# A change to a kernel

A Trainium2 kernel in Tile for eight cores. Each change is traced through the code before it is run; then its result is given, and at the end why.

## The reference

~~~python
import jax, jax.numpy as jnp
from jax import lax
import numpy as np
D_MODEL = 1024
BATCH = 1
SEQ = 512
DEPTH = 2
N_MIXERS = 2
CHUNK = 64
RMS_EPS = 1e-6
RWKV_HEAD = 64
RWKV_HEADS = D_MODEL // RWKV_HEAD
DECAY_LORA = max(32, int(round(1.8 * D_MODEL ** 0.5 / 32)) * 32)
A_LORA = max(32, int(round(1.8 * D_MODEL ** 0.5 / 32)) * 32)
GATE_LORA = max(32, int(round(0.6 * D_MODEL ** 0.8 / 32)) * 32)
GN_EPS = 64e-5
N_SHIFT_MIX = 6
SGU_BLOCK = 128
D_SGU = D_MODEL
SGU_GROUPS = 8
SGU_GROUP_DIM = D_SGU // SGU_GROUPS
LN_EPS = 1e-5
D_FF = -(-8 * D_MODEL // (3 * 256)) * 256
N_A = (DEPTH + 1) // N_MIXERS + (0 if N_MIXERS == 2 else 0)
N_B = DEPTH // N_MIXERS
kernel_name = "rwkv7_sgu_interleaved_sandwich_trunk"
def _rmsnorm(x, g):
    x32 = x.astype(jnp.float32)
    y = x32 * lax.rsqrt(jnp.mean(x32 * x32, axis=-1, keepdims=True) + RMS_EPS)
    return (y * g.astype(jnp.float32)).astype(x.dtype)
def _token_shift(x):
    return jnp.pad(x[:, :-1], ((0, 0), (1, 0), (0, 0)))
def _rwkv7_scan(r, w, k, v, a, b):
    B, T, H, N = r.shape
    def step(S, inp):
        r_t, w_t, k_t, v_t, a_t, b_t = inp
        sa = jnp.einsum('bhij,bhj->bhi', S, a_t)
        S = (S * w_t[:, :, None, :]
             + sa[..., None] * b_t[:, :, None, :]
             + v_t[..., None] * k_t[:, :, None, :])
        y = jnp.einsum('bhij,bhj->bhi', S, r_t)
        return S, y
    xs = tuple(jnp.moveaxis(t, 1, 0) for t in (r, w, k, v, a, b))
    S0 = jnp.zeros((B, H, N, N), jnp.float32)
    _, y = lax.scan(step, S0, xs)
    return jnp.moveaxis(y, 0, 1)
def _rwkv7_time_mix(x, mix, w_rkv, w0, w1, w2, a0, a1, a2, g1, g2,
                    k_k, k_a, r_k, gn_w, gn_b, w_o):
    B, T, D = x.shape
    H, N = RWKV_HEADS, RWKV_HEAD
    f32 = jnp.float32
    xx = _token_shift(x) - x
    xs = x[None] + xx[None] * mix[:, None, None, :]
    r, k, v = jnp.einsum('cbtd,cde->cbte', xs[:3], w_rkv)
    xw, xa, xg = xs[3], xs[4], xs[5]
    w_raw = (w0 + jnp.tanh(xw @ w1) @ w2).astype(f32)
    w_log = -jax.nn.softplus(-w_raw) - 0.5
    decay = jnp.exp(-jnp.exp(w_log))
    a = jax.nn.sigmoid(a0 + (xa @ a1) @ a2)
    g = jax.nn.sigmoid(xg @ g1) @ g2
    heads = lambda t: t.reshape(B, T, H, N).astype(f32)
    kk = heads(k * k_k)
    kk = kk / jnp.maximum(jnp.sqrt(jnp.sum(kk * kk, axis=-1, keepdims=True)), 1e-12)
    k = k * (1.0 + (a - 1.0) * k_a)
    r_h, k_h, v_h, a_h = heads(r), heads(k), heads(v), heads(a)
    y = _rwkv7_scan(r_h, decay.reshape(B, T, H, N), k_h, v_h, -kk, kk * a_h)
    mu = jnp.mean(y, axis=-1, keepdims=True)
    var = jnp.mean(jnp.square(y - mu), axis=-1, keepdims=True)
    y = (y - mu) * lax.rsqrt(var + GN_EPS)
    y = y * gn_w.reshape(H, N).astype(f32) + gn_b.reshape(H, N).astype(f32)
    y = y + jnp.sum(r_h * k_h * r_k.astype(f32), axis=-1, keepdims=True) * v_h
    y = y.reshape(B, T, D).astype(x.dtype)
    return (y * g) @ w_o
def _sgu_mixer(x, w_in, b_in, ln_w, ln_b, ws, bs, w_out):
    B, T, D = x.shape
    h = jax.nn.gelu(x @ w_in + b_in, approximate=False)
    u, v = jnp.split(h, 2, axis=-1)
    v32 = v.astype(jnp.float32)
    mu = jnp.mean(v32, axis=-1, keepdims=True)
    var = jnp.mean(jnp.square(v32 - mu), axis=-1, keepdims=True)
    v = ((v32 - mu) * lax.rsqrt(var + LN_EPS) * ln_w.astype(jnp.float32)
         + ln_b.astype(jnp.float32)).astype(x.dtype)
    n_blk = T // SGU_BLOCK
    vb = v.reshape(B, n_blk, SGU_BLOCK, SGU_GROUPS, SGU_GROUP_DIM)
    chunk_id = jnp.arange(SGU_BLOCK) // CHUNK
    mask = chunk_id[None, :] <= chunk_id[:, None]
    ws_m = jnp.where(mask[None], ws, jnp.zeros((), ws.dtype))
    s = jnp.einsum('gij,bnjgc->bnigc', ws_m, vb) + bs.T[None, None, :, :, None]
    s = s.reshape(B, T, D_SGU)
    return (u * s) @ w_out
def _swiglu(x, w_gate, w_up, w_down):
    return (jax.nn.silu(x @ w_gate) * (x @ w_up)) @ w_down
def setup_float32(seed: int = 0) -> dict:
    key = jax.random.key(0)
    ks = jax.random.split(key, 32)
    D = D_MODEL
    nrm = lambda k, shape, scale: jax.random.normal(k, shape, jnp.float32) * scale
    return {
        "x": nrm(ks[0], (BATCH, SEQ, D), 1.0),
        "norm_gains": 1.0 + nrm(ks[1], (DEPTH, 4, D), 0.1),
        "rwkv_mix": jax.random.uniform(ks[2], (N_A, N_SHIFT_MIX, D), jnp.float32),
        "rwkv_w_rkv": nrm(ks[3], (N_A, 3, D, D), D ** -0.5),
        "rwkv_w0": jax.random.uniform(ks[4], (N_A, D), jnp.float32, -6.5, -1.5),
        "rwkv_w1": nrm(ks[5], (N_A, D, DECAY_LORA), D ** -0.5),
        "rwkv_w2": nrm(ks[6], (N_A, DECAY_LORA, D), 0.5 * DECAY_LORA ** -0.5),
        "rwkv_a0": nrm(ks[7], (N_A, D), 0.1),
        "rwkv_a1": nrm(ks[8], (N_A, D, A_LORA), D ** -0.5),
        "rwkv_a2": nrm(ks[9], (N_A, A_LORA, D), 0.5 * A_LORA ** -0.5),
        "rwkv_g1": nrm(ks[10], (N_A, D, GATE_LORA), D ** -0.5),
        "rwkv_g2": nrm(ks[11], (N_A, GATE_LORA, D), GATE_LORA ** -0.5),
        "rwkv_k_k": 0.85 + nrm(ks[12], (N_A, D), 0.05),
        "rwkv_k_a": 1.0 + nrm(ks[13], (N_A, D), 0.05),
        "rwkv_r_k": -0.04 + nrm(ks[14], (N_A, RWKV_HEADS, RWKV_HEAD), 0.02),
        "rwkv_gn_w": 1.0 + nrm(ks[15], (N_A, D), 0.1),
        "rwkv_gn_b": nrm(ks[16], (N_A, D), 0.02),
        "rwkv_w_o": nrm(ks[17], (N_A, D, D), D ** -0.5),
        "sgu_w_in": nrm(ks[18], (N_B, D, 2 * D_SGU), D ** -0.5),
        "sgu_b_in": nrm(ks[19], (N_B, 2 * D_SGU), 0.02),
        "sgu_ln_w": 1.0 + nrm(ks[20], (N_B, D_SGU), 0.1),
        "sgu_ln_b": nrm(ks[21], (N_B, D_SGU), 0.02),
        "sgu_ws": nrm(ks[22], (N_B, SGU_GROUPS, SGU_BLOCK, SGU_BLOCK), SGU_BLOCK ** -0.5),
        "sgu_bs": 1.0 + nrm(ks[23], (N_B, SGU_GROUPS, SGU_BLOCK), 0.1),
        "sgu_w_out": nrm(ks[24], (N_B, D_SGU, D), D_SGU ** -0.5),
        "ffn_w_gate": nrm(ks[25], (DEPTH, D, D_FF), D ** -0.5),
        "ffn_w_up": nrm(ks[26], (DEPTH, D, D_FF), D ** -0.5),
        "ffn_w_down": nrm(ks[27], (DEPTH, D_FF, D), D_FF ** -0.5),
    }
def reference_float32(x, norm_gains,
              rwkv_mix, rwkv_w_rkv, rwkv_w0, rwkv_w1, rwkv_w2, rwkv_a0, rwkv_a1, rwkv_a2,
              rwkv_g1, rwkv_g2, rwkv_k_k, rwkv_k_a, rwkv_r_k, rwkv_gn_w, rwkv_gn_b, rwkv_w_o,
              sgu_w_in, sgu_b_in, sgu_ln_w, sgu_ln_b, sgu_ws, sgu_bs, sgu_w_out,
              ffn_w_gate, ffn_w_up, ffn_w_down):
    for i in range(DEPTH):
        j = i // N_MIXERS
        h = _rmsnorm(x, norm_gains[i, 0])
        if i % N_MIXERS == 0:
            h = _rwkv7_time_mix(h, rwkv_mix[j], rwkv_w_rkv[j], rwkv_w0[j], rwkv_w1[j],
                                rwkv_w2[j], rwkv_a0[j], rwkv_a1[j], rwkv_a2[j], rwkv_g1[j],
                                rwkv_g2[j], rwkv_k_k[j], rwkv_k_a[j], rwkv_r_k[j],
                                rwkv_gn_w[j], rwkv_gn_b[j], rwkv_w_o[j])
        else:
            h = _sgu_mixer(h, sgu_w_in[j], sgu_b_in[j], sgu_ln_w[j], sgu_ln_b[j],
                           sgu_ws[j], sgu_bs[j], sgu_w_out[j])
        x = x + _rmsnorm(h, norm_gains[i, 1])
        h = _rmsnorm(x, norm_gains[i, 2])
        h = _swiglu(h, ffn_w_gate[i], ffn_w_up[i], ffn_w_down[i])
        x = x + _rmsnorm(h, norm_gains[i, 3])
    return x
_drawn_inputs = setup_float32
def setup_float32(seed=0):
    import zlib
    import numpy as np
    out = dict(_drawn_inputs(seed))
    spreads = {}
    factors = {'rwkv_w1': 3.001,
     'rwkv_w2': 2.974,
     'rwkv_gn_b': 2.967,
     'sgu_b_in': 4.129,
     'sgu_ln_b': 7.808}
    for name, (base, spread) in spreads.items():
        noise = np.random.default_rng([zlib.crc32(name.encode()), seed]).standard_normal(out[name].shape)
        drawn = base * np.exp(spread * noise) if base else spread * noise
        out[name] = __import__('jax').numpy.asarray(drawn.astype(out[name].dtype))
    for name, factor in factors.items():
        out[name] = (out[name] * factor).astype(out[name].dtype)
    return out
def setup_inputs():
    return {k: jnp.asarray(v).astype(jnp.bfloat16) for k, v in setup_float32(0).items()}
def reference(**inputs):
    out = reference_float32(**{k: v.astype(jnp.float32) for k, v in inputs.items()})
    return jax.tree.map(lambda v: v.astype(jnp.bfloat16), out)
~~~

## The kernel

This version passes the check below. Parts that the changes do not touch are left out, as marked.

~~~python
import math
import ml_dtypes
import numpy as np
from concourse import mybir
import concourse.bass as bass
F32 = mybir.dt.float32
BF = mybir.dt.bfloat16
AF = mybir.ActivationFunctionType
OP = mybir.AluOpType
ALL = ("core_a", "core_b", "hbm")
GROUPS = [list(range(8))]
def input_shard_spec():
    return {
        "x": (None, ALL, None),
        "rwkv_w_rkv": (None, None, None, ALL),
        "rwkv_w0": (None, ALL),
        "rwkv_w2": (None, None, ALL),
        "rwkv_a0": (None, ALL),
        "rwkv_a2": (None, None, ALL),
        "rwkv_g2": (None, None, ALL),
        "rwkv_k_k": (None, ALL),
        "rwkv_k_a": (None, ALL),
# ... lines 23 to 33 left out
def kernel(tc, ins, outs):
    nc = tc.nc
    out = outs[0]
    V, S, PE, PL, SP = nc.vector, nc.scalar, nc.tensor, nc.gpsimd, nc.sync
    LAM = math.exp(-0.5)
    from contextlib import ExitStack
    with tc.sbuf_pool(name="sb", bufs=1) as pool, tc.psum_pool(name="ps", bufs=8) as pp, ExitStack() as es:
# ... lines 41 to 43 left out
        def sb(shape, dt=BF, name=None, tag=None):
            cnt[0] += 1
            name = name or f"t{cnt[0]}"
            return cur[0].tile(shape, dt, name=name, tag=tag or name)
        def keep(shape, dt=BF, name=None):
            return pool.tile(shape, dt, name=name)
        def ps(shape=(128, 512), dt=F32):
            cnt[0] += 1
            return pp.tile(list(shape), dt, name=f"ps{cnt[0]}", tag="ps")
        LNE, SIG, SIL, GEL = "natural_log_exp_and_others", "sigmoid_and_others", "silu_and_others", "gelu_and_others"
        SETOF = {AF.Ln: LNE, AF.Exp: LNE, AF.Sigmoid: SIG, AF.Tanh: SIG, AF.Silu: SIL, AF.Gelu: GEL}
        tstate = {"set": None, "last": None, "pre": None}
        def nosync(a, b, why):
            tc.add_manual_dep(a.ins, b.ins.name, mybir.DependencyInfo(mybir.DependencyClass.NoSync, mybir.DependencyReason.DATA), reason=why)
        def table(name):
            p_ = S.preload_act_table_set(name)
            for q_ in tstate["last"] or []:
                nosync(p_, q_, "table order")
            tstate.update(set=name, last=[p_], pre=p_)
        def act(o, i, f, **kw):
            if f in SETOF and SETOF[f] != tstate["set"]:
                table(SETOF[f])
            r_ = S.activation(o, i, f, **kw)
            if f in SETOF:
                nosync(r_, tstate["pre"], "table set")
                tstate["last"].append(r_)
            return r_
        sched = {mybir.EngineType.PE, mybir.EngineType.Activation, mybir.EngineType.DVE, mybir.EngineType.Pool}
        with tc.manual_schedule(engines=sched):
# ... lines 73 to 109 left out
            cen = sb([128, 128], name="cen")
# ... lines 111 to 113 left out
            cmask = sb([128, 256], name="cmask")
            V.memset(cmask[:], 1.0)
            V.memset(cmask[:].rearrange("p (c t) -> p c t", t=64)[:, :, 0:1], 0.0)
            epsg = sb([128, 1], F32, name="epsg")
            V.memset(epsg[:], 64e-5)
            epsl = keep([128, 1], F32, name="epsl")
            V.memset(epsl[:], 1e-5)
            kbias = sb([128, 1], F32, name="kbias")
            V.memset(kbias[:], 0.5 * 20 * math.log(2.0))
            tab = np.zeros((128, 10, 64), np.float32)
            t64 = np.arange(64)
            for li, b in enumerate([1, 2, 4, 8, 16, 32]):
                m_ = ((t64[:, None] // b) % 2 == 1) & (t64[None, :] // b == t64[:, None] // b - 1)
                tab[:, li, :] = np.tile(m_, (2, 1))
            tab[:, 0, :] *= -1.0
            tab[:, 6, :] = -np.tile(tab[0:64, 0, :].T, (2, 1))
            tab[:, 7, :] = -np.tile(t64[:, None] < t64[None, :], (2, 1)).astype(np.float32)
            tab[:, 8, :] = np.tile(t64[:, None] <= t64[None, :], (2, 1))
            tab[:, 9, :] = np.tile(np.eye(64), (2, 1))
            tabd = nc.inline_tensor(np.ascontiguousarray(tab.reshape(128, 640).astype(ml_dtypes.bfloat16)))
            lvm = sb([128, 10, 64], name="lvm")
# ... lines 135 to 149 left out
            PL.memset(wz[:], 0.0)
            def warm(n):
                pz_ = ps()
                for _ in range(n):
                    PE.matmul(pz_[:], lhsT=ones[:], rhs=wz[:], start=True, stop=True)
            def v3(ap):
                return ap.rearrange("p (k t) -> p k t", t=64)
            def square_of(z):
                sq = sb([128, 512])
                act(sq[:], z, AF.Square)
                return sq
# ... lines 161 to 177 left out
            def postnorm(z, xT, i, n):
# ... lines 179 to 186 left out
                return xn
            def gather(dst, dst_all, src, pat):
                with tc.collective(replica_groups=GROUPS, shared_outs=[dst_all], sems=1) as cc:
                    (recv,) = cc.sems
                    inc = cc.remote_dma_broadcast_einops(dst, src, remote_sem=recv, repeat=pat)
                    cc.wait_inc(recv, inc, acquire=[dst_all])
            def a2a(dst, src, pat):
                with tc.collective(replica_groups=GROUPS, shared_outs=[dst], sems=1) as cc:
                    (recv,) = cc.sems
                    inc = cc.remote_dma_broadcast_einops(dst, src, remote_sem=recv, rearrange=pat)
                    cc.wait_inc(recv, inc, acquire=[dst])
            pc = ps([128, 8, 14], BF)
            for k in range(8):
# ... lines 200 to 205 left out
            def gain(i, n):
                return cols[:, :, i * 4 + n].unsqueeze(2).to_broadcast([128, 8, 64])
# ... lines 208 to 211 left out
            table(SIG)
            def mix_of(eng, m):
                eng.tensor_tensor(um[m][:, :, 2:66], h0[:], mixB[:, m], OP.mult)
                eng.tensor_tensor(dm[m][:, :, 0:64], h0[:], um[m][:, :, 2:66], OP.subtract)
            xs, xa = {}, {}
            def xs_of(eng, m):
                mix_of(eng, m)
                xs[m] = sb([128, 8, 65], name=f"xs{m}")
                eng.tensor_tensor(xs[m][:], dm[m][:, :, 0:65], um[m][:, :, 1:66], OP.add)
                xa[m] = sb([128, 8, 8, 65], name=f"xa{m}")
            lh = sb([128, 3, 65], name="lh")
            lg = sb([128, 3, 8, 65], name="lg")
# ... lines 224 to 237 left out
            with tc.collective(replica_groups=GROUPS, shared_outs=[xa[1][:], lg[:], xa[0][:], xa[2][:]], sems=4) as cc:
                pend = []
                def send(dst, src, i, pat):
                    inc = cc.remote_dma_broadcast_einops(dst, src, remote_sem=cc.sems[i], repeat=pat)
                    pend.append((cc.sems[i], inc, dst))
# ... lines 243 to 250 left out
                for s_, inc, dst in pend:
                    cc.wait_inc(s_, inc, acquire=[dst])
            p = ps([128, 16], BF)
            PE.transpose(p[:], vrow[:], ident[0:16, 0:16])
            vc = keep([128, 16], F32, name="vc")
            act(vc[:], p[:], AF.Copy)
            w0, a0, k_k, k_a, gn_w, gn_b, ln_w, ln_b, r_k = [vc[:, i:i + 1] for i in range(9)]
            xT = keep([128, 512], F32, name="xT0")
            V.tensor_copy(xT[:], px[:])
            oka = sb([128, 1], F32, name="oka")
            V.tensor_scalar(oka[:], k_a, -1.0, 1.0, OP.mult, OP.add)
            blkrk = sb([128, 128], name="blkrk")
            V.tensor_scalar(blkrk[:], blk[:], r_k, None, OP.mult)
            def m3(m):
                return m.unsqueeze(1).to_broadcast([128, 4, 64])
            HR = [slice(0, 64), slice(64, 128)]
            G2 = range(2)
            def fix(eng, t):
                eng.tensor_tensor(t[:, :, 1:8, 0], t[:, :, 1:8, 0], t[:, :, 0:7, 64], OP.add)
            def proj(c, g):
                t = ps([128, 256])
                for k in range(8):
                    PE.matmul(t[:], lhsT=wr[:, c * 8 + k, :], rhs=xa[c][:, k, 4 * g:4 * g + 4, 0:64], start=(k == 0), stop=(k == 7))
                return t
            def f2(t):
                return t.rearrange("p c t -> p (c t)")
            pk, kkr, ksq, ssm = ([None] * 2 for _ in range(4))
            en, rn, kk, aen, At, Bt, ka, kp, Kt, rt, Rt, rk, pr, pv, vt = ([None] * 2 for _ in range(15))
            sg = [sb([128, 256], F32) for g in G2]
            ag = [sb([128, 256]) for g in G2]
            cs = [sb([128, 256], F32) for g in G2]
            def pairs(dst, lhs, rhs, start=True):
                for c in range(4):
                    for r in HR:
                        PE.matmul(dst[r, c, :], lhsT=lhs(r, c), rhs=rhs(r, c), start=start, stop=True, skip_group_check=not start)
            fix(V, xa[1])
            for g in G2:
                pk[g] = proj(1, g)
            fix(V, lg)
            lw_ = sb([64, 8, 64], name="lw_")
            act(lw_[:], lg[0:64, 0, :, 0:64], AF.Tanh)
            for g in G2:
                kkr[g] = sb([128, 256])
                V.tensor_scalar(kkr[g][:], pk[g][:], k_k, None, OP.mult)
                ksq[g] = sb([128, 256])
                V.tensor_tensor(ksq[g][:], kkr[g][:], kkr[g][:], OP.mult)
            pw_, pa_ = ps(), ps()
            PE.matmul(pw_[:], lhsT=wa2[0:64, :], rhs=lw_[:], start=True, stop=True)
            PE.matmul(pa_[:], lhsT=wa2[64:128, :], rhs=lg[64:128, 0, :, 0:64], start=True, stop=True)
            for g in G2:
# ... lines 301 to 304 left out
            for g in G2:
                pss = ps([128, 256])
                PE.matmul(pss[:], lhsT=blk[:], rhs=ksq[g][:], start=True, stop=True)
                ssm[g] = sb([128, 256], F32)
                V.tensor_scalar(ssm[g][:], pss[:], 1e-24, None, OP.max)
            for g in G2:
                V.tensor_tensor_scan(cs[g][:], cmask[:], sg[g][:], 0.0, OP.mult, OP.add)
            for g in G2:
                ka[g] = sb([128, 256])
                V.tensor_scalar(ka[g][:], ag[g][:], k_a, oka[:], OP.mult, OP.add)
                kp[g] = sb([128, 256])
                V.tensor_tensor(kp[g][:], pk[g][:], ka[g][:], OP.mult)
            fix(PL, xa[0])
            for g in G2:
                pr[g] = proj(0, g)
                act(ssm[g][:], ssm[g][:], AF.Ln, scale=float(2 ** 20))
                rn[g] = sb([128, 256])
                act(rn[g][:], ssm[g][:], AF.Exp, scale=-0.5, bias=kbias[:])
                en[g] = sb([128, 256])
                act(en[g][:], cs[g][:], AF.Exp, scale=LAM)
                act(ep[g][:, :, 1:65], v3(cs[g][:]), AF.Exp, scale=-LAM)
                kk[g] = sb([128, 256])
                V.tensor_tensor(kk[g][:], kkr[g][:], rn[g][:], OP.mult)
                aen[g] = sb([128, 256])
                V.tensor_tensor(aen[g][:], ag[g][:], en[g][:], OP.mult)
                Bt[g] = sb([128, 4, 64])
                V.tensor_tensor(f2(Bt[g][:]), kk[g][:], aen[g][:], OP.mult)
                At[g] = sb([128, 4, 64])
                V.tensor_tensor(At[g][:], v3(kk[g][:]), ep[g][:, :, 0:64], OP.mult)
            gh = sb([128, 2, 8, 64], name="gh")
            for g in G2:
                rt[g] = sb([128, 256])
                act(rt[g][:], pr[g][:], AF.Copy)
            act(gh[:, 0], lg[:, 1, :, 0:64], AF.Sigmoid)
            act(gh[0:32, 1], lg[0:32, 2, :, 0:64], AF.Sigmoid)
            table(LNE)
            LT = [sb([128, 4, 64]) for g in G2]
            X, XT, pX, pXT, pLT, pz, Z = ([None] * 2 for _ in range(7))
            dg, MT, QT, KD, VV, RA, RU, BD, PT = ([sb([128, 4, 64], name=f"{n}{g}") for g in G2]
                                                  for n in ("dg", "MT", "QT", "KD", "VV", "RA", "RU", "BD", "PT"))
            for g in G2:
                pL, pLT[g] = ps([128, 4, 64]), ps([128, 4, 64])
                pairs(pLT[g], lambda r, c: Bt[g][r, c, :], lambda r, c: At[g][r, c, :])
                pairs(pL, lambda r, c: At[g][r, c, :], lambda r, c: Bt[g][r, c, :])
                V.tensor_tensor(LT[g][:], pLT[g][:], m3(lvm[:, 7, :]), OP.mult)
                X[g] = sb([128, 4, 64], name=f"X0_{g}")
                XT[g] = sb([128, 4, 64], name=f"XT0_{g}")
                V.tensor_tensor(X[g][:], pL[:], m3(lvm[:, 0, :]), OP.mult)
                V.tensor_tensor(X[g][:], X[g][:], m3(id64), OP.add)
                PL.tensor_tensor(dg[g][:], ep[g][:, :, 64:65].to_broadcast([128, 4, 64]), m3(id64), OP.mult)
                V.tensor_tensor(XT[g][:], LT[g][:], m3(lvm[:, 6, :]), OP.mult)
                V.tensor_tensor(XT[g][:], XT[g][:], m3(id64), OP.add)
            fix(PL, xa[2])
            def evac(dst, lhs, rhs, mask=None):
                pt = ps([128, 4, 64])
                pairs(pt, lhs, rhs)
                if mask is None:
                    act(dst[:], pt[:], AF.Copy)
                else:
                    V.tensor_tensor(dst[:], pt[:], m3(lvm[:, mask, :]), OP.mult)
            def f_kr(g):
                Kt[g] = sb([128, 4, 64])
                V.tensor_tensor(f2(Kt[g][:]), kp[g][:], en[g][:], OP.mult)
                Rt[g] = sb([128, 4, 64])
                V.tensor_tensor(Rt[g][:], v3(rt[g][:]), ep[g][:, :, 1:65], OP.mult)
                rk[g] = sb([128, 256])
                PL.tensor_tensor(rk[g][:], rt[g][:], kp[g][:], OP.mult)
            def f_v(g):
                pv[g] = proj(2, g)
                vt[g] = sb([128, 4, 64])
                act(f2(vt[g][:]), pv[g][:], AF.Copy)
            def f_ra(g):
                evac(RA[g], lambda r, c: At[g][r, c, :], lambda r, c: nid[r, r])
            def f_mt(g):
                evac(MT[g], lambda r, c: Kt[g][r, c, :], lambda r, c: At[g][r, c, :], 7)
            def f_vv(g):
                evac(VV[g], lambda r, c: vt[g][r, c, :], lambda r, c: cen[r, r])
            def f_bd(g):
                evac(BD[g], lambda r, c: Bt[g][r, c, :], lambda r, c: dg[g][r, c, :])
            def f_kd(g):
                evac(KD[g], lambda r, c: Kt[g][r, c, :], lambda r, c: dg[g][r, c, :])
            def f_pt(g):
                evac(PT[g], lambda r, c: Bt[g][r, c, :], lambda r, c: Rt[g][r, c, :], 8)
            def f_qt(g):
                evac(QT[g], lambda r, c: Kt[g][r, c, :], lambda r, c: Rt[g][r, c, :], 8)
            def f_ru(g):
                evac(RU[g], lambda r, c: MT[g][r, c, :], lambda r, c: VV[g][r, c, :])
            gg = sb([128, 512])
            gb = sb([128, 512])
            gw = sb([128, 512])
            def f_gg(g):
                pg = ps([128, 256])
                o = slice(g * 256, g * 256 + 256)
                PE.matmul(pg[:], lhsT=g2[:, 0, :], rhs=gh[:, 0, 4 * g:4 * g + 4, :], start=True, stop=False)
                PE.matmul(pg[:], lhsT=g2[0:32, 1, :], rhs=gh[0:32, 1, 4 * g:4 * g + 4, :], start=False, stop=True)
                act(gg[:, o], pg[:], AF.Copy)
            def f_gb(g):
                pb = ps([128, 256])
                o = slice(g * 256, g * 256 + 256)
                PE.matmul(pb[:], lhsT=blkrk[:], rhs=rk[g][:], start=True, stop=True)
                V.tensor_tensor(gb[:, o], pb[:], f2(vt[g][:]), OP.mult)
                PL.tensor_scalar(gb[:, o], gb[:, o], gn_b, None, OP.add)
                PL.tensor_tensor(gb[:, o], gb[:, o], gg[:, o], OP.mult)
                PL.tensor_scalar(gw[:, o], gg[:, o], gn_w, None, OP.mult)
            fills = {1: ([f_kr, f_ra], [f_v]), 2: ([f_mt, f_gg], [f_kd, f_pt]), 3: ([f_vv], [f_bd, f_gb]), 4: ([f_ru], [f_qt]), 5: ([], [])}
            for li in range(1, 6):
                for g in G2:
                    pz[g] = ps([128, 4, 64])
                    Z[g] = sb([128, 4, 64], name=f"Z{li}_{g}")
                    pairs(pz[g], lambda r, c: LT[g][r, c, :], lambda r, c: X[g][r, c, :])
                    if li == 1:
                        pX[g], pXT[g] = ps([128, 4, 64]), ps([128, 4, 64])
                        PE.matmul(f2(pX[g][:]), lhsT=ident[:], rhs=f2(X[g][:]), start=True, stop=True, skip_group_check=True)
                        PE.matmul(f2(pXT[g][:]), lhsT=ident[:], rhs=f2(XT[g][:]), start=True, stop=True, skip_group_check=True)
                for g in G2:
                    V.tensor_tensor(Z[g][:], pz[g][:], m3(lvm[:, li, :]), OP.mult)
                for f in fills[li][0]:
                    for g in G2:
                        f(g)
                for g in G2:
                    XTo = XT[g]
                    if li < 5:
                        pairs(pX[g], lambda r, c: XTo[r, c, :], lambda r, c: Z[g][r, c, :], start=False)
                        X[g] = sb([128, 4, 64], name=f"X{li}_{g}")
                        act(X[g][:], pX[g][:], AF.Copy)
                    pairs(pXT[g], lambda r, c: Z[g][r, c, :], lambda r, c: XTo[r, c, :], start=False)
                    XT[g] = sb([128, 4, 64], name=f"XT{li}_{g}")
                    act(XT[g][:], pXT[g][:], AF.Copy)
                for f in fills[li][1]:
                    for g in G2:
                        f(g)
            PhT = sb([128, 8, 64], name="PhT")
            GT = sb([128, 8, 64], name="GT")
            pS = ps([128, 7, 64])
            pY, W, U = [None] * 2, [None] * 2, [None] * 2
            acc = dict(start=False, skip_group_check=True)
            PE.matmul(pS[:, 0:4, :], lhsT=zer[:], rhs=cmask[:], start=True, stop=True, skip_group_check=True)
            PE.matmul(pS[:, 4:7, :], lhsT=zer[:], rhs=cmask[:, 0:192], start=True, stop=True, skip_group_check=True)
            for c in range(7):
                for r in HR:
                    PE.matmul(pS[r, c, :], lhsT=KD[c // 4][r, c % 4, :], rhs=VV[c // 4][r, c % 4, :], stop=False, **acc)
            pwW = [ps([128, 4, 64]) for g in G2]
            pwU = [ps([128, 4, 64]) for g in G2]
            for g in G2:
                pairs(pwU[g], lambda r, c: XT[g][r, c, :], lambda r, c: RU[g][r, c, :])
                pairs(pwW[g], lambda r, c: XT[g][r, c, :], lambda r, c: RA[g][r, c, :])
                W[g] = sb([128, 4, 64], name=f"W{g}")
                U[g] = sb([128, 4, 64], name=f"U{g}")
                V.tensor_copy(U[g][:], pwU[g][:])
                act(W[g][:], pwW[g][:], AF.Copy)
            for g in G2:
                gs = slice(g * 4, g * 4 + 4)
                for c in range(4):
                    for r in HR:
                        if g * 4 + c < 7:
                            PE.matmul(pS[r, g * 4 + c, :], lhsT=BD[g][r, c, :], rhs=U[g][r, c, :], stop=(g + c == 0), **acc)
                pPh = ps([128, 4, 64])
                pairs(pPh, lambda r, c: W[g][r, c, :], lambda r, c: BD[g][r, c, :])
                V.tensor_tensor(PhT[:, gs, :], pPh[:], dg[g][:], OP.add)
            for g in G2:
                gs = slice(g * 4, g * 4 + 4)
                pG = ps([128, 4, 64])
                pairs(pG, lambda r, c: W[g][r, c, :], lambda r, c: PT[g][r, c, :])
                V.tensor_tensor(GT[:, gs, :], pG[:], Rt[g][:], OP.add)
            for g in G2:
                pY[g] = ps([128, 4, 64])
                PE.matmul(f2(pY[g][:]), lhsT=zer[:], rhs=cmask[:], start=True, stop=True, skip_group_check=True)
            def y_local(g):
                for c in range(4):
                    for r in HR:
                        PE.matmul(pY[g][r, c, :], lhsT=U[g][r, c, :], rhs=PT[g][r, c, :], stop=False, **acc)
                        PE.matmul(pY[g][r, c, :], lhsT=VV[g][r, c, :], rhs=QT[g][r, c, :], stop=(g + c == 0), **acc)
            ST = sb([128, 7, 64], name="ST")
            y4 = sb([128, 512], name="y4")
            yt, rsv = [None] * 2, [None] * 2
            def norm_a(g):
                o = slice(g * 256, g * 256 + 256)
                pYf = f2(pY[g][:])
                ysq = sb([128, 256])
                act(ysq[:], pYf, AF.Square)
                pvar = ps([128, 256])
                PE.matmul(pvar[:], lhsT=blk[:], rhs=ysq[:], start=True, stop=True)
                lnv = sb([128, 256], F32)
                act(lnv[:], pvar[:], AF.Ln, bias=epsg[:], scale=1.0 / 64)
                rsv[g] = sb([128, 256])
                act(rsv[g][:], lnv[:], AF.Exp, scale=-0.5)
                yt[g] = sb([128, 256])
                V.tensor_tensor(yt[g][:], pYf, gw[:, o], OP.mult)
            def norm_b(g):
                o = slice(g * 256, g * 256 + 256)
                V.tensor_tensor(yt[g][:], yt[g][:], rsv[g][:], OP.mult)
                V.tensor_tensor(y4[:, o], yt[g][:], gb[:, o], OP.add)
            for c in range(7):
                V.tensor_copy(ST[:, c, :], pS[:, c, :])
                for r in HR:
                    if c < 6:
                        PE.matmul(pS[r, c + 1, :], lhsT=PhT[r, c + 1, :], rhs=ST[r, c, :], stop=True, **acc)
                for r in HR:
                    PE.matmul(pY[(c + 1) // 4][r, (c + 1) % 4, :], lhsT=ST[r, c, :], rhs=GT[r, c + 1, :], stop=True, **acc)
                if c < 2:
                    y_local(c)
                if c == 4:
                    norm_a(0)
            norm_a(1)
            norm_b(0)
            norm_b(1)
# ... lines 511 to 523 left out
        def load_ffn(i):
            for wt, nm in ((wgt, "ffn_w_gate"), (wup, "ffn_w_up")):
                src = ins[nm][i].rearrange("(p k) e -> p k e", p=128)
                for q in range(2):
                    SP.dma_start(wt[i][:, 4 * q:4 * q + 4, :], src[:, 4 * q:4 * q + 4, :])
            d = ins["ffn_w_down"][i]
            SP.dma_start(wdn[i][:, 0:2, :], d[0:256, :].rearrange("(k p) e -> p k e", p=128))
            SP.dma_start(wdn[i][0:96, 2, :], d[256:352, :])
# ... lines 532 to 547 left out
        wgt.append(sb([128, 8, 352], name="wg1"))
        wup.append(sb([128, 8, 352], name="wu1"))
        wdn.append(sb([128, 3, 1024], name="wd1"))
        wz2 = sb([128, 512], name="wz2")
        def warm(n):
            p_ = ps()
            for _ in range(n):
                PE.matmul(p_[:], lhsT=ones[:], rhs=wz2[:], start=True, stop=True)
        def bc(ap, n=4):
            return ap.unsqueeze(1).to_broadcast([128, n, 64])
        def halves(t):
            return [t[:, 0:4], t[:, 4:8]]
# ... lines 560 to 564 left out
            G2 = sb([128, 8, 128], tag="G2")
# ... lines 566 to 574 left out
        def prep_sum(P):
            pm = ps([128, 64])
            for k in range(8):
                PE.matmul(pm[:], lhsT=ones[:], rhs=P[5][:, k * 64:(k + 1) * 64], start=(k == 0), stop=(k == 7))
            V.tensor_copy(P[4][:], pm[:])
        def rsqrt_of(s, square=False):
            ln = sb([128, 64], F32)
            act(ln[:], s[:], AF.Ln, bias=eps6[:], scale=1.0 / 1024)
# ... lines 583 to 589 left out
        KP = ((0, 2), (2, 2), (4, 4))
# ... lines 591 to 621 left out
        def residual_x(z, rs, xT, i, n):
            t = sb([128, 8, 64], F32, tag="t")
            for f in range(2):
                V.tensor_tensor(halves(t)[f], z[f][:], gain(i, n)[:, 4 * f:4 * f + 4], OP.mult)
            PL.tensor_tensor(t[:], t[:], bc(rs[:], 8), OP.mult)
            xn = sb([128, 512], F32, tag=f"xn{(i * 2 + n // 2) % 2}")
            PL.tensor_tensor(xn[:], t[:].rearrange("p k t -> p (k t)"), xT[:], OP.add)
            return xn
        def gather2(h, nm):
            hx = [sb([128, nk, 512], name=f"{nm}{q}", tag=f"{nm[:2]}{q}") for q, (_, nk) in enumerate(KP)]
            with tc.collective(replica_groups=GROUPS, shared_outs=[t[:] for t in hx], sems=len(KP)) as cc:
                inc = [cc.remote_dma_broadcast_einops(hx[q][:], h[q][:], remote_sem=cc.sems[q], repeat="R p k t -> S p k (R t)")
                       for q in range(len(KP))]
                for q in range(len(KP)):
                    cc.wait_inc(cc.sems[q], inc[q], acquire=[hx[q][:]])
            return [hx[q][:, k, :] for q, (_, nk) in enumerate(KP) for k in range(nk)]
        def out_proj(w, src):
            z = [ps([128, 4, 64]) for _ in range(2)]
            for d in range(8):
                for k in range(8):
                    PE.matmul(z[d // 4][:, d % 4, :], lhsT=w[:, k, d::8], rhs=src[:, k, :], start=(k == 0), stop=(k == 7))
            return z
        MT_ = ((0, 128), (128, 128), (256, 96))
# ... lines 645 to 647 left out
            def mm(m, j, ks):
                o, n = MT_[m]
                for k in ks:
                    PE.matmul(pgu[m, j][0:n, :], lhsT=(wgt, wup)[j][i][:, k, o:o + n], rhs=hx[k], start=(k == 0), stop=(k == 7))
# ... lines 652 to 679 left out
        PIECES = ((0, 4), (4, 2), (6, 2))
# ... lines 681 to 686 left out
                def mm(d, ms):
                    for m in ms:
                        ac, n = acts[m]
                        PE.matmul(pd[d][:], lhsT=wdn[i][0:n, m, d::8], rhs=ac[0:n, :], start=(m == 0), stop=(m == 2))
# ... lines 691 to 713 left out
        with tc.manual_schedule(engines=sched):
            V.memset(wz2[:], 0.0)
            P = prep(xT, 0, 1, 0, 2)
# ... lines 717 to 730 left out
            P = prep(xT, 0, 3, 1, 0)
# ... lines 732 to 760 left out
            P = prep(xT, 1, 1, 1, 2)
# ... lines 762 to 846 left out
~~~

## The check

Each version is built for the chip and then run in the instruction-level simulator with its race detector on. The run must end, and the outputs must be finite and agree with the reference within bounds. A version can fail by a data race, a semaphore race, a deadlock, NaN or inf, wrong values, a read of memory that it has not written, or a refusal by the build. The simulator fills memory that was never written with NaN and refuses most reads of bytes that still belong to an earlier tile. Tile gives a tile its slot at its first write; tiles of one tag take their slots in the order in which the code first writes them, while other ready work may be reordered; a deadlock over slots is found when the kernel is built.

## Change 1, to the kernel above

~~~diff
--- before.py
+++ after.py
@@ -118,8 +118,6 @@
             V.memset(epsg[:], 64e-5)
             epsl = keep([128, 1], F32, name="epsl")
             V.memset(epsl[:], 1e-5)
-            kbias = sb([128, 1], F32, name="kbias")
-            V.memset(kbias[:], 0.5 * 20 * math.log(2.0))
             tab = np.zeros((128, 10, 64), np.float32)
             t64 = np.arange(64)
             for li, b in enumerate([1, 2, 4, 8, 16, 32]):
@@ -257,6 +255,8 @@
             w0, a0, k_k, k_a, gn_w, gn_b, ln_w, ln_b, r_k = [vc[:, i:i + 1] for i in range(9)]
             xT = keep([128, 512], F32, name="xT0")
             V.tensor_copy(xT[:], px[:])
+            kks = sb([128, 1], F32, name="kks")
+            V.tensor_scalar(kks[:], k_k, 1024.0, None, OP.mult)
             oka = sb([128, 1], F32, name="oka")
             V.tensor_scalar(oka[:], k_a, -1.0, 1.0, OP.mult, OP.add)
             blkrk = sb([128, 128], name="blkrk")
@@ -275,7 +275,7 @@
             def f2(t):
                 return t.rearrange("p c t -> p (c t)")
             pk, kkr, ksq, ssm = ([None] * 2 for _ in range(4))
-            en, rn, kk, aen, At, Bt, ka, kp, Kt, rt, Rt, rk, pr, pv, vt = ([None] * 2 for _ in range(15))
+            en, rn, kk, aen, At, Bt, ka, kp, Kt, rt, Rt, pr, pv, vt = ([None] * 2 for _ in range(14))
             sg = [sb([128, 256], F32) for g in G2]
             ag = [sb([128, 256]) for g in G2]
             cs = [sb([128, 256], F32) for g in G2]
@@ -291,7 +291,7 @@
             act(lw_[:], lg[0:64, 0, :, 0:64], AF.Tanh)
             for g in G2:
                 kkr[g] = sb([128, 256])
-                V.tensor_scalar(kkr[g][:], pk[g][:], k_k, None, OP.mult)
+                V.tensor_scalar(kkr[g][:], pk[g][:], kks[:], None, OP.mult)
                 ksq[g] = sb([128, 256])
                 V.tensor_tensor(ksq[g][:], kkr[g][:], kkr[g][:], OP.mult)
             pw_, pa_ = ps(), ps()
@@ -306,7 +306,7 @@
                 pss = ps([128, 256])
                 PE.matmul(pss[:], lhsT=blk[:], rhs=ksq[g][:], start=True, stop=True)
                 ssm[g] = sb([128, 256], F32)
-                V.tensor_scalar(ssm[g][:], pss[:], 1e-24, None, OP.max)
+                V.tensor_scalar(ssm[g][:], pss[:], 1e-24 * 2.0 ** 20, None, OP.max)
             for g in G2:
                 V.tensor_tensor_scan(cs[g][:], cmask[:], sg[g][:], 0.0, OP.mult, OP.add)
             for g in G2:
@@ -314,61 +314,82 @@
                 V.tensor_scalar(ka[g][:], ag[g][:], k_a, oka[:], OP.mult, OP.add)
                 kp[g] = sb([128, 256])
                 V.tensor_tensor(kp[g][:], pk[g][:], ka[g][:], OP.mult)
+            warm(5)
             fix(PL, xa[0])
+            fix(PL, xa[2])
             for g in G2:
                 pr[g] = proj(0, g)
-                act(ssm[g][:], ssm[g][:], AF.Ln, scale=float(2 ** 20))
+            LT = [sb([128, 4, 64]) for g in G2]
+            X, XT, pX, pLT, pL, pz, Z = ([None] * 2 for _ in range(7))
+            dg, MT, QT, KD, VV, RA, RU, BD, PT = ([sb([128, 4, 64], name=f"{n}{g}") for g in G2]
+                                                  for n in ("dg", "MT", "QT", "KD", "VV", "RA", "RU", "BD", "PT"))
+            def exps(g):
+                act(ssm[g][:], ssm[g][:], AF.Ln)
                 rn[g] = sb([128, 256])
-                act(rn[g][:], ssm[g][:], AF.Exp, scale=-0.5, bias=kbias[:])
+                act(rn[g][:], ssm[g][:], AF.Exp, scale=-0.5)
                 en[g] = sb([128, 256])
                 act(en[g][:], cs[g][:], AF.Exp, scale=LAM)
                 act(ep[g][:, :, 1:65], v3(cs[g][:]), AF.Exp, scale=-LAM)
+            def ab_a(g):
                 kk[g] = sb([128, 256])
                 V.tensor_tensor(kk[g][:], kkr[g][:], rn[g][:], OP.mult)
                 aen[g] = sb([128, 256])
                 V.tensor_tensor(aen[g][:], ag[g][:], en[g][:], OP.mult)
+            def ab_b(g):
                 Bt[g] = sb([128, 4, 64])
                 V.tensor_tensor(f2(Bt[g][:]), kk[g][:], aen[g][:], OP.mult)
                 At[g] = sb([128, 4, 64])
                 V.tensor_tensor(At[g][:], v3(kk[g][:]), ep[g][:, :, 0:64], OP.mult)
-            gh = sb([128, 2, 8, 64], name="gh")
-            for g in G2:
-                rt[g] = sb([128, 256])
-                act(rt[g][:], pr[g][:], AF.Copy)
-            act(gh[:, 0], lg[:, 1, :, 0:64], AF.Sigmoid)
-            act(gh[0:32, 1], lg[0:32, 2, :, 0:64], AF.Sigmoid)
-            table(LNE)
-            LT = [sb([128, 4, 64]) for g in G2]
-            X, XT, pX, pXT, pLT, pz, Z = ([None] * 2 for _ in range(7))
-            dg, MT, QT, KD, VV, RA, RU, BD, PT = ([sb([128, 4, 64], name=f"{n}{g}") for g in G2]
-                                                  for n in ("dg", "MT", "QT", "KD", "VV", "RA", "RU", "BD", "PT"))
-            for g in G2:
-                pL, pLT[g] = ps([128, 4, 64]), ps([128, 4, 64])
+            def scores(g):
+                pLT[g], pL[g] = ps([128, 4, 64]), ps([128, 4, 64])
                 pairs(pLT[g], lambda r, c: Bt[g][r, c, :], lambda r, c: At[g][r, c, :])
-                pairs(pL, lambda r, c: At[g][r, c, :], lambda r, c: Bt[g][r, c, :])
+                pairs(pL[g], lambda r, c: At[g][r, c, :], lambda r, c: Bt[g][r, c, :])
+            def init_a(g):
                 V.tensor_tensor(LT[g][:], pLT[g][:], m3(lvm[:, 7, :]), OP.mult)
                 X[g] = sb([128, 4, 64], name=f"X0_{g}")
+                V.tensor_tensor(X[g][:], pL[g][:], m3(lvm[:, 0, :]), OP.mult)
+            def init_b(g):
+                V.tensor_tensor(X[g][:], X[g][:], m3(id64), OP.add)
+            def init_c(g):
                 XT[g] = sb([128, 4, 64], name=f"XT0_{g}")
-                V.tensor_tensor(X[g][:], pL[:], m3(lvm[:, 0, :]), OP.mult)
-                V.tensor_tensor(X[g][:], X[g][:], m3(id64), OP.add)
-                PL.tensor_tensor(dg[g][:], ep[g][:, :, 64:65].to_broadcast([128, 4, 64]), m3(id64), OP.mult)
                 V.tensor_tensor(XT[g][:], LT[g][:], m3(lvm[:, 6, :]), OP.mult)
                 V.tensor_tensor(XT[g][:], XT[g][:], m3(id64), OP.add)
-            fix(PL, xa[2])
-            def evac(dst, lhs, rhs, mask=None):
+            def load_x(g):
+                pX[g] = ps([128, 2, 4, 64])
+                PE.matmul(f2(pX[g][:, 0]), lhsT=ident[:], rhs=f2(X[g][:]), start=True, stop=True, skip_group_check=True)
+                PE.matmul(f2(pX[g][:, 1]), lhsT=ident[:], rhs=f2(XT[g][:]), start=True, stop=True, skip_group_check=True)
+            def z_mm(g):
+                pz[g] = ps([128, 4, 64])
+                pairs(pz[g], lambda r, c: LT[g][r, c, :], lambda r, c: X[g][r, c, :])
+            def z_mask(g, li):
+                Z[g] = sb([128, 4, 64], name=f"Z{li}_{g}")
+                V.tensor_tensor(Z[g][:], pz[g][:], m3(lvm[:, li, :]), OP.mult)
+            def x_up(g, li):
+                pairs(pX[g][:, 0], lambda r, c: XT[g][r, c, :], lambda r, c: Z[g][r, c, :], start=False)
+                X[g] = sb([128, 4, 64], name=f"X{li}_{g}")
+                act(X[g][:], pX[g][:, 0], AF.Copy)
+            def xt_up(g, li):
+                XTo = XT[g]
+                pairs(pX[g][:, 1], lambda r, c: Z[g][r, c, :], lambda r, c: XTo[r, c, :], start=False)
+                XT[g] = sb([128, 4, 64], name=f"XT{li}_{g}")
+                act(XT[g][:], pX[g][:, 1], AF.Copy)
+            def evac(dst, lhs, rhs, mask=None, eng=None):
                 pt = ps([128, 4, 64])
                 pairs(pt, lhs, rhs)
-                if mask is None:
+                if mask is not None:
+                    V.tensor_tensor(dst[:], pt[:], m3(lvm[:, mask, :]), OP.mult)
+                elif eng is V:
+                    V.tensor_copy(dst[:], pt[:])
+                else:
                     act(dst[:], pt[:], AF.Copy)
-                else:
-                    V.tensor_tensor(dst[:], pt[:], m3(lvm[:, mask, :]), OP.mult)
             def f_kr(g):
                 Kt[g] = sb([128, 4, 64])
                 V.tensor_tensor(f2(Kt[g][:]), kp[g][:], en[g][:], OP.mult)
                 Rt[g] = sb([128, 4, 64])
                 V.tensor_tensor(Rt[g][:], v3(rt[g][:]), ep[g][:, :, 1:65], OP.mult)
-                rk[g] = sb([128, 256])
                 PL.tensor_tensor(rk[g][:], rt[g][:], kp[g][:], OP.mult)
+            def f_dg(g):
+                PL.tensor_tensor(dg[g][:], ep[g][:, :, 64:65].to_broadcast([128, 4, 64]), m3(id64), OP.mult)
             def f_v(g):
                 pv[g] = proj(2, g)
                 vt[g] = sb([128, 4, 64])
@@ -378,7 +399,7 @@
             def f_mt(g):
                 evac(MT[g], lambda r, c: Kt[g][r, c, :], lambda r, c: At[g][r, c, :], 7)
             def f_vv(g):
-                evac(VV[g], lambda r, c: vt[g][r, c, :], lambda r, c: cen[r, r])
+                evac(VV[g], lambda r, c: vt[g][r, c, :], lambda r, c: cen[r, r], eng=V)
             def f_bd(g):
                 evac(BD[g], lambda r, c: Bt[g][r, c, :], lambda r, c: dg[g][r, c, :])
             def f_kd(g):
@@ -406,75 +427,105 @@
                 PL.tensor_scalar(gb[:, o], gb[:, o], gn_b, None, OP.add)
                 PL.tensor_tensor(gb[:, o], gb[:, o], gg[:, o], OP.mult)
                 PL.tensor_scalar(gw[:, o], gg[:, o], gn_w, None, OP.mult)
-            fills = {1: ([f_kr, f_ra], [f_v]), 2: ([f_mt, f_gg], [f_kd, f_pt]), 3: ([f_vv], [f_bd, f_gb]), 4: ([f_ru], [f_qt]), 5: ([], [])}
-            for li in range(1, 6):
-                for g in G2:
-                    pz[g] = ps([128, 4, 64])
-                    Z[g] = sb([128, 4, 64], name=f"Z{li}_{g}")
-                    pairs(pz[g], lambda r, c: LT[g][r, c, :], lambda r, c: X[g][r, c, :])
-                    if li == 1:
-                        pX[g], pXT[g] = ps([128, 4, 64]), ps([128, 4, 64])
-                        PE.matmul(f2(pX[g][:]), lhsT=ident[:], rhs=f2(X[g][:]), start=True, stop=True, skip_group_check=True)
-                        PE.matmul(f2(pXT[g][:]), lhsT=ident[:], rhs=f2(XT[g][:]), start=True, stop=True, skip_group_check=True)
-                for g in G2:
-                    V.tensor_tensor(Z[g][:], pz[g][:], m3(lvm[:, li, :]), OP.mult)
-                for f in fills[li][0]:
-                    for g in G2:
-                        f(g)
-                for g in G2:
-                    XTo = XT[g]
-                    if li < 5:
-                        pairs(pX[g], lambda r, c: XTo[r, c, :], lambda r, c: Z[g][r, c, :], start=False)
-                        X[g] = sb([128, 4, 64], name=f"X{li}_{g}")
-                        act(X[g][:], pX[g][:], AF.Copy)
-                    pairs(pXT[g], lambda r, c: Z[g][r, c, :], lambda r, c: XTo[r, c, :], start=False)
-                    XT[g] = sb([128, 4, 64], name=f"XT{li}_{g}")
-                    act(XT[g][:], pXT[g][:], AF.Copy)
-                for f in fills[li][1]:
-                    for g in G2:
-                        f(g)
-            PhT = sb([128, 8, 64], name="PhT")
-            GT = sb([128, 8, 64], name="GT")
-            pS = ps([128, 7, 64])
-            pY, W, U = [None] * 2, [None] * 2, [None] * 2
+            rk = [sb([128, 256]) for g in G2]
+            gh = sb([128, 2, 8, 64], name="gh")
+            exps(0)
+            ab_a(0)
+            ab_b(0)
+            scores(0)
+            f_dg(0)
+            exps(1)
+            ab_a(1)
+            ab_b(1)
+            scores(1)
+            for g in G2:
+                rt[g] = sb([128, 256])
+                act(rt[g][:], pr[g][:], AF.Copy)
+            act(gh[:, 0], lg[:, 1, :, 0:64], AF.Sigmoid)
+            act(gh[0:32, 1], lg[0:32, 2, :, 0:64], AF.Sigmoid)
+            table(LNE)
+            f_dg(1)
+            init_a(0)
+            init_b(0)
+            z_mm(0)
+            f_v(0)
+            init_c(0)
+            load_x(0)
+            init_a(1)
+            init_b(1)
+            z_mm(1)
+            z_mask(0, 1)
+            f_v(1)
+            init_c(1)
+            load_x(1)
+            z_mask(1, 1)
+            fills = {1: [(f_kr, 0), (f_kr, 1), (f_ra, 0), (f_ra, 1), (f_mt, 0), (f_mt, 1)],
+                     2: [(f_vv, 0), (f_vv, 1), (f_kd, 0), (f_kd, 1), (f_pt, 0), (f_pt, 1)],
+                     3: [(f_bd, 0), (f_bd, 1), (f_gg, 0), (f_gb, 0), (f_gg, 1), (f_gb, 1)],
+                     4: [(f_ru, 0), (f_qt, 0), (f_ru, 1), (f_qt, 1)]}
+            for li in range(1, 5):
+                x_up(0, li)
+                x_up(1, li)
+                xt_up(0, li)
+                z_mm(0)
+                xt_up(1, li)
+                z_mm(1)
+                z_mask(0, li + 1)
+                z_mask(1, li + 1)
+                for f, g in fills[li]:
+                    f(g)
+            PhT = [sb([128, 4, 64], name=f"PhT{g}") for g in G2]
+            GT = [sb([128, 4, 64], name=f"GT{g}") for g in G2]
+            pS, pY, W, U, pwU, pwW = ([None] * 2 for _ in range(6))
             acc = dict(start=False, skip_group_check=True)
-            PE.matmul(pS[:, 0:4, :], lhsT=zer[:], rhs=cmask[:], start=True, stop=True, skip_group_check=True)
-            PE.matmul(pS[:, 4:7, :], lhsT=zer[:], rhs=cmask[:, 0:192], start=True, stop=True, skip_group_check=True)
-            for c in range(7):
-                for r in HR:
-                    PE.matmul(pS[r, c, :], lhsT=KD[c // 4][r, c % 4, :], rhs=VV[c // 4][r, c % 4, :], stop=False, **acc)
-            pwW = [ps([128, 4, 64]) for g in G2]
-            pwU = [ps([128, 4, 64]) for g in G2]
-            for g in G2:
+            ST = sb([128, 7, 64], name="ST")
+            for g in G2:
+                xt_up(g, 5)
+            for g in G2:
+                n = 4 - g
+                pS[g] = ps([128, n, 64])
+                PE.matmul(pS[g][:], lhsT=zer[:], rhs=cmask[:, 0:64 * n], start=True, stop=True, skip_group_check=True)
+                for c in range(n):
+                    for r in HR:
+                        PE.matmul(pS[g][r, c, :], lhsT=KD[g][r, c, :], rhs=VV[g][r, c, :], stop=False, **acc)
+            def wu(g):
+                pwU[g], pwW[g] = ps([128, 4, 64]), ps([128, 4, 64])
                 pairs(pwU[g], lambda r, c: XT[g][r, c, :], lambda r, c: RU[g][r, c, :])
                 pairs(pwW[g], lambda r, c: XT[g][r, c, :], lambda r, c: RA[g][r, c, :])
                 W[g] = sb([128, 4, 64], name=f"W{g}")
                 U[g] = sb([128, 4, 64], name=f"U{g}")
                 V.tensor_copy(U[g][:], pwU[g][:])
                 act(W[g][:], pwW[g][:], AF.Copy)
-            for g in G2:
-                gs = slice(g * 4, g * 4 + 4)
-                for c in range(4):
+            def bdu(g):
+                for c in range(4 - g):
                     for r in HR:
-                        if g * 4 + c < 7:
-                            PE.matmul(pS[r, g * 4 + c, :], lhsT=BD[g][r, c, :], rhs=U[g][r, c, :], stop=(g + c == 0), **acc)
-                pPh = ps([128, 4, 64])
-                pairs(pPh, lambda r, c: W[g][r, c, :], lambda r, c: BD[g][r, c, :])
-                V.tensor_tensor(PhT[:, gs, :], pPh[:], dg[g][:], OP.add)
-            for g in G2:
-                gs = slice(g * 4, g * 4 + 4)
-                pG = ps([128, 4, 64])
-                pairs(pG, lambda r, c: W[g][r, c, :], lambda r, c: PT[g][r, c, :])
-                V.tensor_tensor(GT[:, gs, :], pG[:], Rt[g][:], OP.add)
-            for g in G2:
+                        PE.matmul(pS[g][r, c, :], lhsT=BD[g][r, c, :], rhs=U[g][r, c, :], stop=(g + c == 0), **acc)
+            pPh, pG = [None] * 2, [None] * 2
+            def phi_mm(g):
+                pPh[g] = ps([128, 4, 64])
+                pairs(pPh[g], lambda r, c: W[g][r, c, :], lambda r, c: BD[g][r, c, :])
+            def phi_add(g):
+                V.tensor_tensor(PhT[g][:], pPh[g][:], dg[g][:], OP.add)
+            def g_mm(g):
+                pG[g] = ps([128, 4, 64])
+                pairs(pG[g], lambda r, c: W[g][r, c, :], lambda r, c: PT[g][r, c, :])
+            def g_add(g):
+                V.tensor_tensor(GT[g][:], pG[g][:], Rt[g][:], OP.add)
+            def y_local(g):
                 pY[g] = ps([128, 4, 64])
                 PE.matmul(f2(pY[g][:]), lhsT=zer[:], rhs=cmask[:], start=True, stop=True, skip_group_check=True)
-            def y_local(g):
                 for c in range(4):
                     for r in HR:
                         PE.matmul(pY[g][r, c, :], lhsT=U[g][r, c, :], rhs=PT[g][r, c, :], stop=False, **acc)
                         PE.matmul(pY[g][r, c, :], lhsT=VV[g][r, c, :], rhs=QT[g][r, c, :], stop=(g + c == 0), **acc)
-            ST = sb([128, 7, 64], name="ST")
+            def st_copy(c):
+                V.tensor_copy(ST[:, c, :], pS[c // 4][:, c % 4, :])
+            def s_step(c):
+                for r in HR:
+                    PE.matmul(pS[(c + 1) // 4][r, (c + 1) % 4, :], lhsT=PhT[(c + 1) // 4][r, (c + 1) % 4, :], rhs=ST[r, c, :], stop=True, **acc)
+            def y_step(c):
+                for r in HR:
+                    PE.matmul(pY[(c + 1) // 4][r, (c + 1) % 4, :], lhsT=ST[r, c, :], rhs=GT[(c + 1) // 4][r, (c + 1) % 4, :], stop=True, **acc)
             y4 = sb([128, 512], name="y4")
             yt, rsv = [None] * 2, [None] * 2
             def norm_a(g):
@@ -494,17 +545,40 @@
                 o = slice(g * 256, g * 256 + 256)
                 V.tensor_tensor(yt[g][:], yt[g][:], rsv[g][:], OP.mult)
                 V.tensor_tensor(y4[:, o], yt[g][:], gb[:, o], OP.add)
-            for c in range(7):
-                V.tensor_copy(ST[:, c, :], pS[:, c, :])
-                for r in HR:
-                    if c < 6:
-                        PE.matmul(pS[r, c + 1, :], lhsT=PhT[r, c + 1, :], rhs=ST[r, c, :], stop=True, **acc)
-                for r in HR:
-                    PE.matmul(pY[(c + 1) // 4][r, (c + 1) % 4, :], lhsT=ST[r, c, :], rhs=GT[r, c + 1, :], stop=True, **acc)
-                if c < 2:
-                    y_local(c)
-                if c == 4:
-                    norm_a(0)
+            wu(0)
+            wu(1)
+            bdu(0)
+            phi_mm(0)
+            phi_add(0)
+            st_copy(0)
+            bdu(1)
+            phi_mm(1)
+            s_step(0)
+            phi_add(1)
+            st_copy(1)
+            g_mm(0)
+            s_step(1)
+            g_add(0)
+            st_copy(2)
+            g_mm(1)
+            s_step(2)
+            y_local(0)
+            g_add(1)
+            st_copy(3)
+            s_step(3)
+            for c in range(3):
+                y_step(c)
+            st_copy(4)
+            s_step(4)
+            norm_a(0)
+            y_local(1)
+            st_copy(5)
+            s_step(5)
+            y_step(3)
+            y_step(4)
+            y_step(5)
+            st_copy(6)
+            y_step(6)
             norm_a(1)
             norm_b(0)
             norm_b(1)
~~~

### Trace

1. The hunks in order.
 - `kbias` goes.
 - `kks` = 1024·`k_k` comes, an F32 [128,1] tile.
 - The list of names changes: `rk` leaves it and is made later as two tiles; `pXT` is dropped and `pL` becomes a list.
 - `kkr` uses `kks`; the floor of `ssm` becomes 1e-24·2^20; Ln loses its scale and Exp its bias.
 - `warm(5)` and an early `fix(PL, xa[2])` are added.
 - The setup is cut into `exps`, `ab_a`, `ab_b`, `scores`, `init_*`, `load_x`, `z_mm`, `z_mask`, `x_up`, `xt_up`.
 - `pX[g]` and `pXT[g]` become one PSUM tile `pX[g]` of [128,2,4,64].
 - `f_vv` evacuates on Vector; `f_dg` is split out.
 - The level loop is software-pipelined.
 - `pS`, `PhT` and `GT` are split per g, and the state chain is reordered.

2. Scaling. `kkr` is 1024 times larger, so `ksq` and the block sum are 2^20 times larger, and the floor follows. `Ln(ssm)` is now the earlier `Ln(2^20·ssm)`. `Exp(-0.5·)` gives 1/(1024·sqrt(s)); before, the bias 0.5·20·ln2 undid that factor. Now `kk = kkr*rn` has 1024/1024 = 1. Equal result.

3. New operands. `kks` is written by Vector from `vc` before `kkr` reads it as an F32 pointer scalar. `warm(5)` writes a PSUM tile from `ones` and `wz`; `wz` is memset earlier, while the definition of `ones` is in lines left out. `fix(PL, xa[2])` touches SBUF only, after the collective's `wait_inc`, and before `f_v` projects `xa[2]`. `V.tensor_copy(dst[:], pt[:])` in `f_vv` has one PSUM input and an SBUF output, which is legal.

4. Do the split functions read a name before it is set? `rk` and `gh` are made before the first call. `exps(0)`, `ab_a(0)`, `ab_b(0)`, `scores(0)` fill `rn`, `en`, `Bt`, `At` in that order. `rt` is made before `f_kr`. `f_kr` precedes `f_mt`, `f_kd`, `f_pt` and `f_qt`; `f_dg` precedes `f_kd` and `f_bd`; `f_vv` and `f_mt` precede `f_ru`; `f_gg` precedes `f_gb` for each g. Each read has its writer earlier.

5. Activation tables. The first Ln in `exps(0)` uses LNE. `exps(1)` stays in it. The Sigmoids on `gh` select SIG, and `table(LNE)` returns before `norm_a`. Copies are not in `SETOF`. This sequence is sound.

6. Can eight PSUM slots run out? At `scores(1)` the live tiles are `pr0`, `pr1`, `pLT0`, `pL0`, `pLT1`, `pL1`: six. In the level loop they are `pX0`, `pX1`, `pz0`, `pz1` plus an evacuation tile or two. At `wu(1)` they are `pS0`, `pS1` and four `pwU`/`pwW`: six. Later `pS0`, `pS1`, `pPh1` or the `pG` tiles, `pY0`, `pY1` and `pvar` stay below eight. Every release has its reader ahead of the allocation that needs it, so no cycle appears.

7. Loop order of the levels. At li = 1, `x_up(0,1)` takes `XT0` and `Z1`; `xt_up(0,1)` then takes the old `XT` through `XTo`; `z_mm(0)` takes `LT` and the new `X1`; `z_mask(0,2)` makes `Z2`. At li = 4, `z_mask(·,5)` makes `Z5`, and `xt_up(g,5)` finishes. The recurrence matches the earlier one, provided the accumulator in `pX` still holds X and XT.

8. Does it hold them? `pX[g]` is 2·4·64 = 512 fp32 per partition, 2048 bytes, exactly one bank. `load_x` issues
 `PE.matmul(f2(pX[g][:, 0]), ..., start=True, ...)` and then
 `PE.matmul(f2(pX[g][:, 1]), ..., start=True, ...)`.
 The first writes X0 to columns 0–255 over all four quadrants and sets their written-bits. The second is also a first matmul. By the Trainium skill's PSUM page, such a matmul clears the bits of the whole 2 KiB bank in the quadrants it writes, not only its own columns, and leaves the data. It then sets the bits of columns 256–511. So columns 0–255 hold X0 with clear bits.

9. What reads that state? `x_up(g,1)` runs `pairs(pX[g][:, 0], ..., start=False)`. A matmul without the first flag overwrites where the bit is clear. For c = 0, r = 0–63, columns 0–63 get XT0ᵀ·Z1 alone in place of X0 + XT0ᵀ·Z1. The r = 64–127 matmul uses other quadrants whose bits are also clear, so it overwrites too. The same holds for c = 1, 2, 3. Nothing between the two loads and this write sets the bits again; `skip_group_check=True` changes no flag.

10. Was the earlier code exposed? It had `pX[g]` and `pXT[g]` in separate tiles, each padded to its own bank with a single start over 256 columns, so both kept their bits. The earlier `pS` had two starts in one bank, but both wrote zeros, where overwriting and adding agree.

11. Consequence. `X1` keeps only the level-1 off-diagonal blocks; the identity and level 0 are gone. `Z2` = mask2·(L·X1) then lacks its main term L·I. At later levels the bits are set and the sums accumulate, but X0 never returns. The `pX[:, 1]` half keeps its bits, so XT starts right and receives wrong `Z2` to `Z5`. XT then misses most inverse terms coupling tokens beyond blocks of four, which reaches `U`, `W`, the state and `y4`. All values are sums of bounded products, so they stay finite; `pvar` plus `epsg` stays positive.

12. State chain. `st_copy(3)` reads `pS[0][:,3]`, `s_step(3)` writes `pS[1][:,0]`, and `st_copy(6)` reads `pS[1][:,2]`, within n = 3. `y_local(0)` precedes `y_step(0..2)`; `norm_a(0)` follows all of chunk group 0; `y_local(1)` precedes `y_step(3)`. In `pS[g]` one start covers the whole tile, and its base is zero.

13. Does the shared bank add a collision? Scalar reads `pX[:, 0]` while TensorE is to write `pX[:, 1]`; Tile tracks that overlap by bank and orders the pair.

14. Weighing. No race, unset read, slot cycle or illegal operand appears in the printed lines. The loss of X0 in `load_x` is certain on any schedule, since TensorE's matmuls run in program order. The forecast is finite wrong values; the remaining doubt is whether the error exceeds the check's bounds.

Verdict before the run: it gives wrong values (chance of passing: 7 in 100).

### Result

The version gave wrong values.

~~~text
AssertionError: relative error 1.585921e-01 > 2e-2
assert 0.15859213579252604 < 0.02
~~~

## Trying a fix

Steps 8 and 9 found it: in `load_x` the second `start=True` strips the bits of X0. That fits the message's relative error 0.15859213579252604 against the bound 0.02. The second load must fill its half without clearing the bank.

~~~diff
--- before.py
+++ after.py
@@ -358,5 +358,5 @@
                 pX[g] = ps([128, 2, 4, 64])
                 PE.matmul(f2(pX[g][:, 0]), lhsT=ident[:], rhs=f2(X[g][:]), start=True, stop=True, skip_group_check=True)
-                PE.matmul(f2(pX[g][:, 1]), lhsT=ident[:], rhs=f2(XT[g][:]), start=True, stop=True, skip_group_check=True)
+                PE.matmul(f2(pX[g][:, 1]), lhsT=ident[:], rhs=f2(XT[g][:]), start=False, stop=True, skip_group_check=True)
             def z_mm(g):
                 pz[g] = ps([128, 4, 64])
~~~

The first load clears the whole bank's bits in all four quadrants, so the second, with `start=False`, overwrites columns 256-511 and sets their bits while X0 keeps its own. TensorE keeps the two in program order. No tile or slot is added. The other merged accumulators, `pS[g]` and `pY[g]`, have one start each over their whole tile. The remaining risk is a second numerical fault hidden by the first. Chance of passing: 93 in 100.

The patched version passed the check.

The pass confirms that the second start was the only fault this check sees. The patch cures it, though it was not run on a chip. It adds no instruction and gives up no part of the change; the second load now relies on TensorE's program order behind the first. The forecast's "other merged accumulators" misnames `pS[g]` and `pY[g]`: the change split `pS`, and `pY[g]` was already one tile per g.

## Why change 1 failed

The deciding rule is the Trainium skill's, on its PSUM page: a first matmul clears the bits over the bank times the written quadrants, and a later matmul without the flag overwrites where a bit is clear. Before the change, `pX` and `pXT` were separate tiles, each padded to its own bank, with one start each. By the measured trn2 rule a chip would compute the same wrong sums with no error raised; that was not run.

The trace in hindsight. Steps 8 and 9 decided it. Recounted: 2·4·64·4 = 2048 bytes is one bank; six PSUM tiles are live at `scores(1)` and at `wu(1)`; 1024 cancels against sqrt(2^20). The failing run settled the open doubt of step 14, whether the lost term exceeds the bound. The patched version differs from the failing one in a single flag, so its pass speaks for the scaling, the slot counts and the state chain of steps 2, 6 and 12 together, in the simulator. Step 3 left the definition of `ones` to unprinted lines.

To carry over. When two PSUM accumulators are merged into one tile, check whether both now lie in one 2 KiB bank and share a 32-partition quadrant, and whether a second `start=True` there precedes a `start=False` matmul onto the first one's nonzero data.
